# A change to a kernel

A Trainium2 kernel in raw Bass. Each change is traced through the code before it is run; then its result is given, and at the end why.

## The inputs

From the reference program:

~~~python
D_MODEL = 1024
BATCH = 1
SEQ = 512
DEPTH = 1
ROPE_THETA = 10000.0
NORM_EPS = 1e-6
Q_BLOCK = 128
DIFF_HEADS = 4
DIFF_HEAD_DIM = 64
DIFF_V_DIM = 2 * DIFF_HEAD_DIM
DIFF_WIDTH = DIFF_HEADS * DIFF_V_DIM
DIFF_QK_COLS = DIFF_HEADS * 2 * DIFF_HEAD_DIM
MLA_HEADS = 4
MLA_NOPE = 128
MLA_ROPE = 64
MLA_V = 128
MLA_Q_RANK = 384
MLA_KV_RANK = 256
MLA_WIDTH = MLA_HEADS * MLA_V
SPLIT_SIZES = (DIFF_QK_COLS, DIFF_QK_COLS, DIFF_WIDTH, DIFF_WIDTH,
               MLA_Q_RANK, MLA_KV_RANK, MLA_ROPE, MLA_WIDTH,
               D_MODEL, D_MODEL)
IN_COLS = sum(SPLIT_SIZES)
GRID_W = 64
CTX_LEN = 256
N_MIXERS = 2
N_HY_LAYERS = (DEPTH + N_MIXERS - 1) // N_MIXERS
N_ML_LAYERS = DEPTH // N_MIXERS
EPS = 1e-6
SHORT_W = 3
HY_EMB_BANDS = 16
HY_EMB_DIM = 1 + 2 * HY_EMB_BANDS
HY_FILTER_WIDTH = 64
HY_MAX_DECAY = math.log(1e-2) / 0.3
HY_MIN_DECAY = math.log(1e-2) / 1.5
ML_INNER = 2 * D_MODEL
ML_HEADS = 4
ML_HEAD_DIM = ML_INNER // ML_HEADS
ML_QKV_BLOCK = 4
def setup_inputs(seed=0):
    out = dict(first_inputs(seed))
    for name, value in second_inputs(seed + 1).items():
        if name != "x":
            out[name + "_2"] = value
    return out
def setup_inputs(seed=0):
    import zlib
    import numpy as np
    out = dict(_drawn_inputs(seed))
    spreads = {}
    factors = {'diff_lambda_q1': 8.0,
     'diff_lambda_k1': 5.835,
     'diff_lambda_q2': 200.0,
     'diff_lambda_k2': 2.683,
     'diff_subln': 4.235,
     'mla_q_norm': 8.0,
     'mla_kv_norm': 8.0,
     'mod_b_2': 3.383,
     'norm_g_2': 8.0,
     'final_g_2': 19.799,
     'hy_b_in_2': 8.0,
     'hy_sc_b_2': 8.0,
     'hy_f_b1_2': 8.0,
     'hy_f_b2_2': 7.698,
     'hy_f_b3_2': 7.082,
     'hy_freq_2': 8.0,
     'hy_b_out_2': 200.0,
     'ffn_conv_b_2': 59.027}
    for name, (base, spread) in spreads.items():
        noise = np.random.default_rng([zlib.crc32(name.encode()), seed]).standard_normal(out[name].shape)
        drawn = base * np.exp(spread * noise) if base else spread * noise
        out[name] = jnp.asarray(drawn.astype(out[name].dtype))
    for name, factor in factors.items():
        out[name] = (out[name] * factor).astype(out[name].dtype)
    return out
~~~

## The kernel

This version passes the check below. Parts that the changes do not touch are left out, as marked.

~~~python
from contextlib import ExitStack
import math
import numpy as np
import concourse.bass as bass
from concourse import mybir
F32 = mybir.dt.float32
BF16 = mybir.dt.bfloat16
F32R = mybir.dt.float32r
I32 = mybir.dt.int32
ALU = mybir.AluOpType
ACT = mybir.ActivationFunctionType
AX = mybir.AxisListType
P = 128
SEQ, D = 512, 1024
TT = SEQ // P
KD = D // P
NORM_EPS = 1e-6
HEADS = 4
HALF = 32
UNITS = 2 * HEADS
Q_RANK, KV_RANK = 384, 256
KQ, KKV = Q_RANK // P, KV_RANK // P
DIFF_SCALE = 64 ** -0.5
# ... lines 24 to 27 left out
ROWS, COLS = SEQ // 64, 64
# ... lines 29 to 31 left out
FW = 64
# ... lines 33 to 58 left out
for _name, _n in (("ident", P), ("norm_in", KD), ("norm_g1", KD), ("norm_g2", KD), ("q_norm", KQ), ("kv_norm", KKV),
                  ("hy_b_in", 24), ("hy_sc_w", 72), ("hy_sc_b", 24), ("conv_w", 9 * KF), ("conv_b", KF),
                  ("cond", KD), ("mod_b", 4 * KD), ("minus_t", TT), ("f_b", 3), ("freq", 1)):
    SMALL[_name] = slice(_at, _at + _n)
# ... lines 63 to 66 left out
for _name, _n in (("pos_emb", SEQ), ("f_w1", FW), ("f_w2", FW), ("f_w3", 2 * FW)):
    EARLY[_name] = slice(_at, _at + _n)
# ... lines 69 to 72 left out
for _name, _n in (("inv_freq", HALF), ("lam", 4 * 64), ("subln", P)):
    ROWED[_name] = slice(_at, _at + _n)
# ... lines 75 to 81 left out
C_DOWN = C_UP + KF // 2
DOWN_K = (8, 8, 6)
N_CHUNKS = C_DOWN + 2 * len(DOWN_K)
# ... lines 85 to 91 stand in the diff
def build_program(nc, x_d, pos_d, stream_d, mod_d, mod_b_d, small_d, early_d, rowed_d, masks_d,
                  tables_d, deltas_d, rows_d, spill_d, mod_spill_d, out_d):
    ctx = ExitStack()
    sems = {}
    def sem(name):
        if name not in sems:
            sems[name] = ctx.enter_context(nc.semaphore(name))
        return sems[name]
    with ctx:
# ... lines 101 to 119 left out
        hT = sb_twice("hT", [P, KD, SEQ])
        ring = sb_twice("ring", [P, RING, SLOT])
        mod_g = sb("mod_g", [P, 2, D])
        row = sb_twice("row", [P, D])
        small = sb("small", [P, N_SMALL])
        pos_sb = sb("pos_sb", [P, TT], I32)
        masks = sb("masks", [P, 2, P], BF16)
        stat = sb("stat", [P, 96])
        sums = sb("sums", [P, 64])
# ... lines 129 to 132 left out
        bank = [ctx.enter_context(nc.psum_tensor(f"bank{i}", [P, 512], F32))[:, :] for i in range(8)]
        def at(kb, n, tiles=None):
            ap = arena[:, int(kb * 256):int(kb * 256) + n]
            return ap if tiles is None else ap.rearrange("p (a b) -> p a b", a=tiles)
        ident = small[:, SMALL["ident"]]
        def sm(name, i, parts=P):
# ... lines 139 to 145 stand in the diff
        kn = at(32, 2048, HEADS)
        mv = at(40, 2048, TT)
        qrT = at(48, 1024, 2)
        krT = at(52, 512)
# ... lines 150 to 152 left out
        cqT = at(91, KQ * SEQ, KQ)
        ckv_low = at(65, KKV * SEQ, KKV)
        ckvT = at(71, KKV * SEQ, KKV)
        roped = [at(75, 2048, TT), at(83, 2048, TT)]
        kr2 = at(83, TT * P, TT)
        qr = at(85, 1024, TT)
# ... lines 159 to 169 left out
        o_sq = at(73, 512, TT)
        o_tok = [at(107, 512, TT), at(109, 512, TT)]
        sgd = at(91, KD * SEQ, KD)
        sgm = at(32, KD * SEQ, KD)
# ... lines 174 to 190 left out
        rope_tmp = row[:, SEQ:D]
# ... lines 192 to 216 left out
        x_low = x_sb[:].rearrange("p a (b c) -> p (a b) c", c=SEQ)
# ... lines 218 to 223 left out
        SS, RS, SS_L, RS_L, SS_H, RS_H, SS2, RS2 = 0, 4, 8, 16, 24, 32, 40, 44
        MHALF, ONE, NLAM, CSILU, RNORM = 64, 68, 69, 70, 78
        def st(c, n=1, parts=P):
            return stat[0:parts, c:c + n]
        def chunk(c):
            return ring[:, slot_of(c), :]
        def chunk_landed(eng, c, more=0):
# ... lines 231 to 240 left out
        FIRST_MGATE = len(pieces)
        pieces += [(C_MGATE, j, "fill_done", 4) for j in range(4)]
        FIRST_GATE = len(pieces)
# ... lines 244 to 290 left out
        def score_place(a, i):
            return ((2 + a, 384), (4, 256 * a), (2 + a, 0), (a, 0))[i]
# ... lines 293 to 297 left out
        NORM_BANK = (2, 3)
        N2_BANKS = (1, 2)
# ... lines 300 to 307 stand in the diff
            return {"n1": 1, "lat": 5, "x3_left": 21, "x3": 25, "x4_left": 29, "x4": 33}[name] + i
        def mod_sum(j):
            return mod_back[:, j * P:(j + 1) * P]
        cq_low = chunk(C_UQ)[:, KQ * UQ_W:KQ * UQ_W + KQ * SEQ].rearrange("p (k t) -> p k t", k=KQ)
# ... lines 312 to 319 left out
        def _(sp):
# ... lines 321 to 333 left out
            sp.dma_start(masks[:], masks_d.rearrange("p (a b) -> p a b", a=2)).then_inc(sem("constants_in"), 16)
# ... lines 335 to 344 left out
            with nc.sync.Fori(0, 7, 2) as past:
                for t in range(2):
                    c = C_UP + 2 + t
                    sp.wait_ge(sem("up_done"), 4 * past + 4 * (t + 1))
                    sp.dma_start(chunk(c), stream_d[past + c]).then_inc(sem(f"chunk_landed{slot_of(c)}"), 16)
# ... lines 350 to 356 left out
        def _(pe):
# ... lines 358 to 366 left out
            def product3(out, lefts, rights, start=True, stop=True, terms=((0, 0), (0, 1), (1, 0))):
                passes = [(part(l[i]), part(r[j])) for i, j in terms
                          for l, r in zip(lefts, rights)]
                for n, (l, r) in enumerate(passes):
                    ins = nc.tensor.matmul(out, l, r, start=start and n == 0, stop=stop and n == len(passes) - 1)
                return ins
# ... lines 373 to 376 left out
            def first_tiles(p, low_input, b0, name, tag, readers, turned, between=None, tile_end=None):
                turned(0)
                turned(1)
                for k in range(KD):
                    pe.wait_ge(sem(f"{tag}_high"), k + 1)
                    for i in range(PIECES):
                        low, high = piece_parts(p + i)
                        if k == 0:
                            pe.wait_ge(sem("piece_high"), p + i + 1)
# ... lines 386 to 391 left out
                for i in range(PIECES):
                    low, high = piece_parts(p + i)
                    pe.wait_ge(sem("piece_low"), p + i + 1)
# ... lines 395 to 402 left out
            def split_tile(p, low_input, b, name, out, count):
                pe.wait_ge(sem("piece_low"), p + 1)
                take(b, out, count)
                low, high = piece_parts(p)
                product3(bank[b], [(high[:, k, :], low[:, k, :]) for k in range(KD)],
                         [(hT[:, k, :], low_input[:, k, :]) for k in range(KD)]).then_inc(sem(name), 1)
# ... lines 409 to 421 left out
            def first_chunk():
                for k in range(KD):
                    pe.wait_ge(sem("n1_high"), k + 1)
                    if k % 2 == 0:
                        pe.wait_ge(sem("piece_high"), k // 2 + 1)
# ... lines 427 to 434 left out
                for q in range(PIECES):
                    pe.wait_ge(sem("piece_low"), q + 1)
                    pe.wait_ge(sem("input_split"), low_at("n1", 2 * q + 1))
                    low, high = piece_parts(q)
                    for m in range(TT):
                        tokens = slice(m * P, (m + 1) * P)
                        product3(bank[4 + m], [(hT[:, 2 * q + i, tokens], x_low[:, 2 * q + i, tokens]) for i in range(2)],
                                 [(high[:, i * 512:(i + 1) * 512], low[:, i * 512:(i + 1) * 512]) for i in range(2)],
                                 start=False, stop=q == PIECES - 1, terms=((0, 1), (1, 0))).then_inc(sem("in_done"), 1)
            def project_tokens(p, n_pieces, width, b0, name, held_by, inputs, high_part, low_part, by_tile=0,
                               between=None):
# ... lines 446 to 452 left out
                for q in range(n_pieces - by_tile):
                    pe.wait_ge(sem("piece_low"), p + q + 1)
# ... lines 455 to 461 left out
                if by_tile:
                    pe.wait_ge(sem("piece_low"), p + n_pieces)
# ... lines 464 to 501 left out
            pe.wait_ge(sem("piece_low"), FIRST_UQ + KQ)
            uq = [piece_parts(FIRST_UQ + k) for k in range(KQ)]
            for m in range(TT):
                tokens = slice(m * P, (m + 1) * P)
                take(4 + m, "qr_out", m + 1)
                product3(bank[4 + m][:, 0:256], [(cqT[:, k, tokens], cq_low[:, k, tokens]) for k in range(KQ)],
                         [two_parts(w, None, slice(512, 768)) for w in uq]).then_inc(sem("latq_done"), 1)
            for h in range(HEADS):
                take(4 + h, "qn_out", h + 1)
                product3(bank[4 + h], [two_parts(w, None, slice(h * P, (h + 1) * P)) for w in uq],
                         [(cqT[:, k, :], cq_low[:, k, :]) for k in range(KQ)]).then_inc(sem("latq_done"), 1)
            pe.wait_ge(sem("lat_low"), KQ + KKV)
            pe.wait_ge(sem("piece_low"), FIRST_UKV + 1)
            ukv = [piece_parts(FIRST_UKV + j) for j in range(2)]
            for h in range(HEADS):
                take(4 + h, "latk_out", h + 1)
                product3(bank[4 + h], [two_parts(ukv[0], k, slice(h * P, (h + 1) * P)) for k in range(KKV)],
                         [(ckvT[:, k, :], ckv_low[:, k, :]) for k in range(KKV)]).then_inc(sem("latk_done"), 1)
            pe.wait_ge(sem("qr_out"), TT)
            for b in range(2):
                take(b, "qrT_out", b + 1)
                turn(b, [qr[:, m, b * P:(b + 1) * P] for m in range(TT)]).then_inc(sem("qr_turned"), 1)
            pe.wait_ge(sem("piece_low"), FIRST_UKV + 2)
            for m in range(TT):
                tokens = slice(m * P, (m + 1) * P)
                take(4 + m, "latk_out", HEADS + m + 1)
                product3(bank[4 + m], [(ckvT[:, k, tokens], ckv_low[:, k, tokens]) for k in range(KKV)],
                         [two_parts(ukv[1], k, slice(0, 512)) for k in range(KKV)]).then_inc(sem("latk_done"), 1)
            pe.wait_ge(sem("constants_in"), 48)
            def scores(u):
# ... lines 532 to 538 stand in the diff
                    pe.wait_ge(sem("qrT_out"), 2)
# ... lines 540 to 567 stand in the diff
                    for k in range(KD):
# ... lines 569 to 582 stand in the diff
                    b = 5 + i % 2
                    pe.wait_ge(sem("probs_ready"), 4 * u + i + 1)
                    take(b, "pT_out", 4 * u + i + 1)
                    turn(b, [p1[:, OFF[i] + j * P:OFF[i] + (j + 1) * P] for j in range(i + 1)]).then_inc(sem("p_turned"), 1)
                def weigh(i):
                    pe.wait_ge(sem("pT_out"), 4 * u + i + 1)
                    v = mv if latent else dv
                    if i == 0:
                        take(7, "o_read", u + 1)
                    product(bank[7][:, i * P:(i + 1) * P],
                            [(pT[i % 2][:, j * P:(j + 1) * P], v[:, j, h * P:(h + 1) * P])
                             for j in range(i + 1)]).then_inc(sem("pv_done"), 1)
                turn_probs(0)
                turn_probs(1)
                weigh(0)
# ... lines 598 to 619 stand in the diff
                if i:
                    pe.wait_ge(sem("net_out"), i)
                else:
# ... lines 623 to 630 stand in the diff
                    net_layer(NET_AFTER.index(i), 4)
            for i in range(2 * KD):
                o = ((qT, kT), (qn, dv))[i // KD]
                d = i % KD
                if d == 0:
                    pe.wait_ge(sem("oT_low"), (HEADS, UNITS)[i // KD])
                if i % 2 == 0:
                    pe.wait_ge(sem("piece_low"), FIRST_PD + i // 2 + 1)
                low, high = piece_parts(FIRST_PD + i // 2)
                c = slice(i % 2 * P, (i % 2 + 1) * P)
                take(d, "merge_out", i + 1)
                product3(bank[d], [(high[:, k, c], low[:, k, c]) for k in range(HEADS)],
                         [(o[0][:, k, :], o[1][:, k, :]) for k in range(HEADS)]).then_inc(sem("merge_done"), 1)
            def modulation(j):
# ... lines 645 to 649 left out
                for c in range(j * KD, (j + 1) * KD):
                    ins = nc.tensor.matmul(bank[3][:, c:c + 1], mod_sum(c), st(ONE), start=True, stop=True)
                ins.then_inc(sem("modc_done"), 1)
                take(2, "modg_out", j + 1)
                nc.tensor.matmul(bank[2], ones_sq, mod_g[:, j // 2, (j % 2) * 512:(j % 2) * 512 + 512],
                                 start=True, stop=True).then_inc(sem("modg_done"), 1)
            def abs_norm(n):
# ... lines 657 to 659 left out
                nc.tensor.matmul(bank[b][0:1, :], st(ONE), abs_sum[n], start=True, stop=True).then_inc(sem("norm_done"), 1)
            def wo_tile(i):
                n, m = i // TT, i % TT
                p, tokens, out = FIRST_WO + PIECES * n, slice(m * P, (m + 1) * P), bank[i % 2]
                lefts, rights = [], []
# ... lines 665 to 670 left out
                if m == 0:
                    for k in range(KD):
                        if n == 0:
                            pe.wait_ge(sem("sgd_high"), k + 1)
                        if k % 2 == 0:
                            pe.wait_ge(sem("piece_high"), p + k // 2 + 1)
                        product3(out, lefts[k:k + 1], rights[k:k + 1], start=k == 0, stop=False, terms=((0, 0),))
                    for low_left in (n, 1 - n):
                        for k in range(KD):
                            if low_left and n == 0:
                                pe.wait_ge(sem("sgd_low"), k + 1)
                            if not low_left and k % 2 == 0:
                                pe.wait_ge(sem("piece_low"), p + k // 2 + 1)
# ... lines 684 to 686 left out
                elif m < TT - 1:
                    product3(out, lefts, rights).then_inc(sem("wo_done"), 1)
# ... lines 689 to 756 left out
            def turn_normed(tag, src, k, banks):
# ... lines 758 to 763 left out
                turn(b, [src[:, m, k * P:(k + 1) * P] for m in range(TT)]).then_inc(sem(f"{tag}_turned"), 1)
# ... lines 765 to 868 left out
            with nc.tensor.Fori(0, 2 * KF - first, 8) as done:
                for t in range(8):
                    i = first + t
                    pe.wait_ge(sem("piece_low"), done + (FIRST_UP + i + 1))
# ... lines 873 to 884 left out
        def _(act):
            def wait(name, count):
                act.wait_ge(sem(name), count)
            def copy(out, in_):
                return nc.scalar.activation(out, in_, ACT.Copy)
            def split_high(p, past=0):
# ... lines 891 to 894 left out
                if p >= PIECES:
                    name, count = piece_done(p - PIECES)
                    wait(name, 2 * past + count)
                low, high = piece_parts(p)
                copy(part(high), low).then_inc(sem("piece_high"), 1)
            squares = [0]
            def square(x, c, name, i, scratch=junk):
# ... lines 902 to 905 left out
                nc.scalar.activation(scratch[:, 0:x.shape[1]], x, ACT.Square, accum_out=st(c)).then_inc(sem("squares_done"), 1)
# ... lines 907 to 912 left out
            for k in range(KD):
                wait("n1_turned", k + 1)
                nc.scalar.activation(part(hT[:, k, :]), bank[k % 4], ACT.Identity, scale=sm("norm_in", k)).then_inc(sem("n1_high"), 1)
                if k in (1, 3):
                    split_high(2 + k // 2)
            nc.scalar.activation(st(CSILU, KD), small[:, SMALL["cond"]], ACT.Silu).then_inc(sem("cond_ready"), 1)
# ... lines 919 to 921 left out
            def net_out(i):
                wait("net_angle", i + 1)
                rows = slice(0, FW if i < 2 else P)
                nc.scalar.activation(net[0][rows, :], net[1][rows, :], ACT.Sin).then_inc(sem("net_out"), 1)
# ... lines 926 to 928 left out
            def input_out(i):
# ... lines 930 to 933 left out
                else:
                    c = LAT_W * (i // 4 - 3)
# ... lines 936 to 947 stand in the diff
            for p in range(4, 15):
                split_high(p)
# ... lines 950 to 974 left out
            for i in range(1 + KQ + KKV):
                wait("lat_turned", i + 1)
                b = bank[i % 4]
                if i == 0:
                    ins = copy(krT, b)
                elif i <= KQ:
                    ins = nc.scalar.activation(part(cqT[:, i - 1, :]), b, ACT.Identity, scale=sm("q_norm", i - 1))
                else:
                    ins = nc.scalar.activation(part(ckvT[:, i - 1 - KQ, :]), b, ACT.Identity, scale=sm("kv_norm", i - 1 - KQ))
                ins.then_inc(sem("lat_out"), 1)
            split_high(FIRST_UKV)
            for h in range(HEADS):
                wait("latq_done", TT + h + 1)
                nc.scalar.activation(qn[:, h, :], bank[4 + h], ACT.Identity, scale=-MLA_SCALE).then_inc(sem("qn_out"), 1)
            split_high(FIRST_UKV + 1)
            for h in range(HEADS):
                wait("latk_done", h + 1)
                copy(kn[:, h, :], bank[4 + h]).then_inc(sem("latk_out"), 1)
            for b in range(2):
                wait("qr_turned", b + 1)
                nc.scalar.activation(qrT[:, b, :], bank[b], ACT.Identity, scale=-MLA_SCALE).then_inc(sem("qrT_out"), 1)
            for m in range(TT):
                wait("latk_done", HEADS + m + 1)
                copy(mv[:, m, :], bank[4 + m]).then_inc(sem("latk_out"), 1)
                split_high(FIRST_MGATE + m)
            def exps(u):
# ... lines 1001 to 1007 stand in the diff
                        wait("probs_ready", 4 * u)
                    for i in range(TT):
                        b, c = score_place(a, i)
                        n = (i + 1) * P
                        p = (probs2 if a else probs1[u % 2])[:, OFF[i]:OFF[i] + n]
# ... lines 1013 to 1018 stand in the diff
            def probs_out(u):
                for i in range(TT):
# ... lines 1021 to 1025 left out
            def output_out(u):
                wait("o_turned", u + 1)
                high, whole = (qn, dv) if u >= HEADS else (qT, kT)
                copy(whole[:, u % HEADS, :], bank[6])
                copy(part(high[:, u % HEADS, :]), bank[6]).then_inc(sem("oT_out"), 1)
            exps(0)
            fill_out(0)
            for u in range(UNITS):
# ... lines 1034 to 1039 stand in the diff
                if u:
                    output_out(u - 1)
                if u >= 2:
                    split_high(FIRST_GATE + u - 2)
            act.dma_start(early, early_d).then_inc(sem("early_in"), 16)
            split_high(FIRST_GATE + 6)
            split_high(FIRST_GATE + 7)
            wait("mod_pool_done", MOD_POOL)
            for i in range(12):
                if i - 2 in NET_AFTER:
                    net_out(NET_AFTER.index(i - 2))
                split_high(FIRST_GATE + 8 + i)
                wait("gate_done", i + 1)
                dst = sgd[:, 4 + i, :] if i < 4 else sgm[:, i - 4, :]
                nc.scalar.activation(dst, bank[i % 4], ACT.Sigmoid).then_inc(sem("gate_out"), 1)
                if i == 2:
                    output_out(UNITS - 1)
                    nc.scalar.activation(sgd[:, 0:4, :], sgd[:, 0:4, :], ACT.Sigmoid).then_inc(sem("sgd_ready"), 1)
            act.dma_start(norm_row, rows_d[0:1, :].partition_broadcast(P).rearrange("p a d -> p (a d)")).then_inc(sem("norm_row_in"), 16)
            wait("o_ready", UNITS)
            wait("mod_spilled", 16 * MOD_POOL // 2)
            act.dma_start(bias_row, rows_d[3:4, :]).then_inc(sem("filter_rows_in"), 16)
            wait("gate_done", 12)
# ... lines 1063 to 1085 left out
            def decay_out(i):
# ... lines 1087 to 1089 left out
                nc.scalar.activation(decay[i % 2], deltas[:, n * 512:n * 512 + 512], ACT.Exp,
                                     scale=sm("minus_t", t)).then_inc(sem("decay_ready"), 1)
# ... lines 1092 to 1101 left out
            def modg_copy(j):
                wait("modg_done", j + 1)
                copy(mod_g[:, j // 2, (j % 2) * 512:(j % 2) * 512 + 512], bank[2]).then_inc(sem("modg_out"), 1)
# ... lines 1105 to 1151 left out
            def high_out(tag, s, banks):
                for k in range(KD):
                    wait(f"{tag}_turned", k + 1)
                    nc.scalar.activation(part(hT[:, k, :]), bank[banks[k % len(banks)]], ACT.Identity,
                                         scale=modc[:, (2 * s + 1) * KD + k:(2 * s + 1) * KD + k + 1],
# ... lines 1157 to 1163 left out
            def hy_out(dst, b, tile, name):
                nc.scalar.activation(dst, bank[b], ACT.Identity, scale=sm("hy_sc_w", 24 + tile),
                                     bias=hy_mid[:, tile:tile + 1]).then_inc(sem(name), 1)
                nc.scalar.activation(bank[b], bank[b], ACT.Identity, bias=sm("hy_b_in", tile)).then_inc(sem(name), 1)
# ... lines 1168 to 1243 left out
            def up_step(j, past=0):
                split_high(FIRST_UP + 2 * j + 4, past)
                if j >= 2:
                    wait("hid_out", past + (j - 1))
                    copy(part(hid_highs)[:, past + (j - 2), :], hid[:, past + (j - 2), :]).then_inc(sem("hid_high"), 1)
# ... lines 1249 to 1251 left out
            def silu(j, past=0):
                wait("conv_done", past + j)
# ... lines 1254 to 1267 left out
            def store_left(m):
                wait("x_rs", 2 * TT + m + 1)
                nc.scalar.activation(out_tok[m][:, 0:512], out_tok[m][:, 0:512], ACT.Copy, scale=st(RS_L + m)).then_inc(sem("y_left"), 1)
# ... lines 1271 to 1282 left out
        def _(pool):
            steps = [0]
            def wait(name, count):
                pool.wait_ge(sem(name), count)
            def link(ins):
                steps[0] += 1
                ins.then_inc(sem("pool_step"), 1)
                pool.wait_ge(sem("pool_step"), steps[0])
            def rsqrt(dst, src, n, width, name):
                link(nc.gpsimd.tensor_scalar(st(dst, n), st(src, n), 1.0 / width, NORM_EPS, ALU.mult, ALU.add))
                nc.gpsimd.tensor_tensor(st(dst, n), st(dst, n), st(MHALF, n), ALU.pow).then_inc(sem(name), 1)
# ... lines 1294 to 1296 left out
            def rsqrt_sum(dst, src, left, name):
                link(nc.gpsimd.tensor_scalar(st(dst), st(src), 1.0 / D, st(left), ALU.mult, ALU.add))
                nc.gpsimd.tensor_tensor(st(dst), st(dst), st(MHALF), ALU.pow).then_inc(sem(name), 1)
            link(nc.gpsimd.memset(st(MHALF, 4), -0.5))
            nc.gpsimd.memset(st(ONE), 1.0).then_inc(sem("one_ready"), 1)
# ... lines 1302 to 1307 left out
            def load_dve(j):
                if j == 0:
                    wait("pT_out", 4 * UNITS)
                    wait("pv_done", 4 * UNITS)
                elif j == 1:
                    wait("o_ready", UNITS)
# ... lines 1314 to 1321 left out
            def head_roots(h):
                wait("o_ss", h + 1)
                rsqrt(RS_H + 4 * (h % 2), SS_H + 4 * (h % 2), 4, P, "roots")
# ... lines 1325 to 1328 left out
            cb = st(CSILU, KD).unsqueeze(2).broadcast_to([P, KD, C])
            for j in range(MOD_POOL):
# ... lines 1331 to 1344 left out
                if j == ROOTS_AFTER[0]:
                    latent_roots()
# ... lines 1347 to 1353 stand in the diff
            load_dve(1)
            wait("o_turned", UNITS)
# ... lines 1356 to 1360 left out
            def split_low(p, past=0):
                wait("piece_high", past + (p + 1))
                subtract(*piece_parts(p)).then_inc(sem("piece_low"), 1)
# ... lines 1364 to 1424 left out
            def up_step(j, past=0):
                split_low(FIRST_UP + 2 * j + 4, 2 * past)
                if j >= 2:
                    wait("hid_high", past + (j - 1))
# ... lines 1429 to 1434 left out
            with nc.gpsimd.Fori(0, 13, 4) as past:
                for t in range(4):
                    up_step(2 + t, past)
# ... lines 1438 to 1448 left out
        def _(dve):
            steps = [0]
            V = nc.vector
            def wait(name, count):
                dve.wait_ge(sem(name), count)
            def link(ins):
                steps[0] += 1
                ins.then_inc(sem("dve_step"), 1)
                dve.wait_ge(sem("dve_step"), steps[0])
            def split_low(p):
                wait("piece_high", p + 1)
                low, high = piece_parts(p)
                V.tensor_tensor(part(low), low, part(high), ALU.subtract).then_inc(sem("piece_low"), 1)
            def wrap(r, a, k, quarter):
# ... lines 1463 to 1466 left out
                link(V.scalar_tensor_tensor(out=r, in0=k, scalar=-PI_2, in1=r, op0=ALU.mult, op1=ALU.add))
                link(V.scalar_tensor_tensor(out=r, in0=k, scalar=-PI_3, in1=r, op0=ALU.mult, op1=ALU.add))
# ... lines 1469 to 1476 stand in the diff
            split_low(0)
            for k in range(KD):
                wait("n1_high", k + 1)
                V.scalar_tensor_tensor(out=part(x_low[:, k, :]), in0=bank[k % 4], scalar=sm("norm_in", k), in1=part(hT[:, k, :]),
# ... lines 1481 to 1490 left out
            for i, t in enumerate((sin_t, cos_t)):
                wrap(t, ang, rope_tmp[:, 0:128], i).then_inc(sem("angle_ready"), 1)
# ... lines 1493 to 1496 left out
            prod = rope_tmp[:, 0:128].rearrange("p (a c) -> p a c", a=2)
            link(V.tensor_tensor(prod, lam[:, :, 0, :], lam[:, :, 1, :], ALU.mult))
            V.tensor_reduce(sums[:, 62:64], prod, AX.X, ALU.add).then_inc(sem("lambda_sums"), 1)
# ... lines 1500 to 1509 left out
            def mod_chunk(j):
                C = MOD_DVE_COLS
                wait(f"modw_in{j % 2}", 16 * (MOD_POOL // 2 + j // 2 + 1))
                acc = mod_g[:].rearrange("p a b -> p (a b)")[:, j * C:(j + 1) * C]
                w = modw_dve[j % 2]
                for k in range(KD):
                    ins = V.scalar_tensor_tensor(out=acc, in0=w[:, k, :], scalar=st(CSILU + k), in1=acc, op0=ALU.mult, op1=ALU.add)
                    if k < KD - 1:
                        link(ins)
                ins.then_inc(sem("mod_dve_done"), 1)
# ... lines 1520 to 1533 stand in the diff
                def angles(t):
                    return t.rearrange("p (m one c) -> p m one c", m=TT, one=1)
                src, out = by_pair(lat[:, :, 640:704]), by_pair(kr2[:, :, 0:64])
                t4 = rope_tmp[:, 0:TT * 64].rearrange("p (m two c) -> p m two c", m=TT, two=2)
                V.tensor_tensor(t4[:, :, 0:1], src[:, :, 1:2], angles(nsin_t), ALU.mult)
                link(V.tensor_tensor(t4[:, :, 1:2], src[:, :, 0:1], angles(sin_t), ALU.mult))
                link(V.tensor_tensor(out, src, angles(cos_t).broadcast_to([P, TT, 2, HALF]), ALU.mult))
# ... lines 1541 to 1545 left out
            for i in range(8):
                wait("in_done", in_done_at(i))
                wait("rope_out", i) if i else wait("lambda_sums", 1)
                rope_tile(roped[i // 4][:, i % 4, :], in_bank(i), i % 4, 8).then_inc(sem("rope_out"), 1)
# ... lines 1550 to 1554 left out
            link(V.tensor_scalar(st(NLAM), sums[:, 61:62], sums[:, 60:61], LAMBDA_INIT, ALU.subtract, ALU.subtract))
# ... lines 1556 to 1559 left out
            for s, (a, n) in enumerate(((0, Q_RANK), (Q_RANK, KV_RANK))):
                for m in range(TT):
                    ins = V.tensor_scalar(lat[:, m, a:a + n], lat[:, m, a:a + n], st(RS_L + 4 * s + m), None, ALU.mult)
# ... lines 1563 to 1569 left out
                V.scalar_tensor_tensor(out=part(low[:, k, :]), in0=bank[(i + 1) % 4], scalar=norm, in1=part(high[:, k, :]),
                                       op0=ALU.mult, op1=ALU.subtract).then_inc(sem("lat_low"), 1)
            for m in range(TT):
# ... lines 1573 to 1579 stand in the diff
            sub = rowed[:, ROWED["subln"]].unsqueeze(1).broadcast_to([P, HEADS, P])
            for m in range(TT):
                g = dgate[:, m, :].rearrange("p (h c) -> p h c", h=HEADS)
                V.scalar_tensor_tensor(out=g, in0=g, scalar=1.0 - LAMBDA_INIT, in1=sub, op0=ALU.mult,
                                       op1=ALU.mult).then_inc(sem("dgate_ready"), 1)
            for p in range(FIRST_MGATE, FIRST_GATE):
                split_low(p)
# ... lines 1587 to 1593 stand in the diff
                    return V.tensor_reduce(sums[:, o:o + 1], bank[b][:, c:c + (i + 1) * P], AX.X, ALU.min)
                for i in range(TT):
                    ins = maximum(0, i)
                if not latent:
                    ins = maximum(1, 1)
                ins.then_inc(sem("neg_max"), 1)
                if not latent:
                    for i in (0, 2, 3):
                        ins = maximum(1, i)
                    ins.then_inc(sem("neg_max"), 1)
            def combine(u):
# ... lines 1605 to 1613 left out
                link(V.tensor_scalar(weighted, sums[:, base + 8:base + 12], st(NLAM), None, ALU.mult))
# ... lines 1615 to 1617 left out
                for i in range(TT):
                    s = slice(OFF[i], OFF[i] + (i + 1) * P)
                    V.scalar_tensor_tensor(out=probs1[u % 2][:, s], in0=probs2[:, s], scalar=ratio[:, i:i + 1],
                                           in1=probs1[u % 2][:, s], op0=ALU.mult, op1=ALU.add).then_inc(sem("probs_ready"), 1)
            def output(u):
                base = 32 * (u % 2)
                o = o_tok[u % 2]
                wait("pv_done", 4 * u + 4)
                if u >= 2:
# ... lines 1627 to 1639 stand in the diff
                    link(V.tensor_tensor(o, o, r, ALU.mult))
                    g = dgate
# ... lines 1642 to 1645 left out
            def split_output(u):
                high, low = ((qn, dv) if u >= HEADS else (qT, kT))
# ... lines 1648 to 1652 left out
            for u in range(UNITS):
                if u + 1 < UNITS:
# ... lines 1655 to 1658 left out
                if u + 1 < UNITS:
                    combine(u + 1)
                if u >= 2:
                    split_output(u - 2)
                    split_low(FIRST_GATE + u - 2)
            gate_output(UNITS - 1)
            split_output(UNITS - 2)
            wait("mod_b_in", 16)
            wait("cond_ready", 1)
            for p in range(FIRST_GATE + 6, FIRST_PD + 4):
                split_low(p)
                if p == FIRST_GATE + 9:
                    split_output(UNITS - 1)
# ... lines 1672 to 1677 left out
            wait("gate_out", 12)
# ... lines 1679 to 1748 left out
            def scale_n2(m):
                wait("x2_rs", m + 1)
                wait("x2_ready", m + 1)
                V.tensor_scalar(x_norm[:, m, :], x_sb[:, m, :], st(RS2 + m), None, ALU.mult).then_inc(sem("n2_scaled"), 1)
# ... lines 1753 to 1802 left out
            def halves(ap):
# ... lines 1804 to 1823 left out
            def pointwise(c, beside):
# ... lines 1825 to 1840 left out
                groups = step(V.tensor_tensor(u[:, 1], u[:, 1], bf[:, 0], ALU.add))
# ... lines 1842 to 1923 left out
            V.reciprocal(st(RNORM, KD), bank[2][:, 0:KD]).then_inc(sem("rnorm_read"), 1)
# ... lines 1925 to 1951 left out
            for i in range(2 * TT + 1):
# ... lines 1953 to 1959 left out
                if i > TT:
# ... lines 1961 to 1963 left out
                    V.tensor_scalar(x_norm[:, m, :], x_sb[:, m, :], st(RS + m), None, ALU.mult).then_inc(sem("n3_scaled"), 1)
            input_full("n3", 1, N3_BANKS, hT_low)
            input_low("n3", hT_low)
            def conv_step(j, past=0):
                wait("up_done", 2 * past + (2 * j + 1))
                if j >= 2:
                    wait("hid_out", past + (j - 1))
                out = conv[j % 2].rearrange("p (r c) -> p r c", c=COLS)
                src = bank[2 * j % 8].rearrange("p (r c) -> p r c", c=COLS)
                for t, (dr, dc) in enumerate(TAPS):
# ... lines 1974 to 1977 left out
                    else:
                        dve.wait_ge(sem("tap_added"), 8 * past + (8 * j + t))
# ... lines 1980 to 1984 left out
            def gate_step(j, past=0):
                wait("silu_out", past + (j + 1))
                wait("up_done", 2 * past + (2 * j + 2))
                V.tensor_tensor(hid[:, past + j, :], conv[j % 2], bank[(2 * j + 1) % 8], ALU.mult).then_inc(sem("hid_out"), 1)
# ... lines 1989 to 1996 left out
            for i in range(2 * TT + 1):
# ... lines 1998 to 2007 left out
                if i > TT:
                    m = i - TT - 1
                    wait("x_rs", 2 * TT + m + 1)
                    V.tensor_scalar(out_tok[m][:, 512:D], out_tok[m][:, 512:D], st(RS_L + m), None, ALU.mult).then_inc(sem("y_ready"), 1)
# ... lines 2012 to 2026 left out
    both = np.stack([np.cos(angle), np.sin(angle)])
# ... lines 2028 to 2033 left out
def kernel(**inputs):
# ... lines 2035 to 2063 left out
    for half in (0, FW):
        stream[C_FOUT, half:half + FW, 0:2 * D] = a["hy_f_wout_2"][0]
    hy = a["hy_w_in_2"][0]
    for c in range(4):
        tiles = [8 + 2 * c, 16 + 2 * c, 9 + 2 * c, 17 + 2 * c]
# ... lines 2069 to 2104 left out
    for half in (0, FW):
# ... lines 2106 to 2113 left out
    masks = np.zeros((P, 2, P), f32)
    masks[:, 0, :] = np.eye(P)
    masks[:, 1, :] = np.where(np.arange(P)[None, :] > np.arange(P)[:, None], MASKED, 0.0)
    rows = np.stack([a["norm_final"], a["hy_b_out_2"][0], a["final_g_2"], a["hy_bias_2"][0]])
# ... lines 2118 to 2132 left out
~~~

## The check

Each version is built for the chip and then run in the instruction-level simulator with its race detector on. The run must end, and the outputs must be finite and agree with the reference within bounds. A version can fail by a data race, a semaphore race, a deadlock, NaN or inf, wrong values, a read of memory that it has not written, or a refusal by the build. The simulator fills memory that was never written with NaN and refuses most reads of bytes that still belong to an earlier tile. The race detector takes semaphore waits and drains, with what follows from them, as order. Queue order serves between TensorE's matmuls and transposes, except in the row-tile case below; on another engine it does not order a compute instruction's write after an earlier compute instruction's read, whatever the distance. It also counts as data races, when nothing orders them, two engines on one PSUM bank and 32-partition quadrant, reads included; two matmuls from different row tiles of one tiling mode into one bank and quadrant; and two Pool instructions in which different Q7 cores both read or both write the same 16 partitions, the cores being counted from each operand's start partition. A wait on an engine's compute instruction covers its earlier compute instructions. Most reads of SBUF or PSUM bytes last written under another tensor's name are refused, padding included.

## Change 1, to the kernel above

~~~diff
--- before.py
+++ after.py
@@ -85,7 +85,7 @@
 BY_TOKENS = (C_DQ, C_DK, C_DV, C_LAT0, C_LAT1, C_DGATE, C_MGATE, C_WO0, C_WO1, C_HYO, C_HYO + 1)
 LAT_W = (Q_RANK + KV_RANK + 2 * HALF) // 2
 PIECE = SLOT // 4
-NET_AFTER = (2, 4, 6)
+NET_AFTER = (2, 4, 7)
 PIECES = 4
 def slot_of(c):
     return RING - 1 if c == C_FOUT else (c if c < C_FOUT else c - 1) % (RING - 1)
@@ -139,7 +139,6 @@
             c = SMALL[name].start + i
             return small[0:parts, c:c + 1]
         qT = at(0, 2048, HEADS)
-        q_map = [qT, mod_g[:].rearrange("p a (b c) -> p (a b) c", c=SEQ)]
         kT = at(8, 2048, HEADS)
         dv = at(16, 2048, TT)
         qn = at(24, 2048, HEADS)
@@ -300,8 +299,11 @@
         N3_BANKS = (4, 5, 6, 7)
         def exps_before(u):
             return 8 * min(u, HEADS) + 4 * max(u - HEADS, 0)
-        def scores_at(u):
+        def maxima_at(u):
             return 2 * u + 2 if u < HEADS else 2 * HEADS + u - HEADS + 1
+        def key_half(h, i):
+            at_head = h if i % 2 == 0 else (h - 1) % HEADS
+            return at_head // 2, slice(at_head % 2 * 64, at_head % 2 * 64 + 64)
         def squares_at(name, i):
             if name in ("x1", "x2"):
                 return 13 + 2 * i + (name == "x2")
@@ -532,7 +534,6 @@
                 latent, h = u >= HEADS, u % HEADS
                 if u == 0:
                     pe.wait_ge(sem("qk_out"), 8)
-                    pe.wait_ge(sem("q_cleared"), 2)
                 if u == HEADS:
                     pe.wait_ge(sem("latk_out"), 2 * HEADS)
                     pe.wait_ge(sem("qn_out"), HEADS)
@@ -540,28 +541,38 @@
                 done = exps_before(u + 1)
                 for b in range(5):
                     take(b, "exp_out", done)
-                for a in range(1 if latent else 2):
-                    for i in (0, 2, 3, 1):
-                        if a == 1 and i == 1:
-                            pe.wait_ge(sem("scores_done"), 2 * u + 1)
-                        b, c = score_place(a, i)
-                        n = (i + 1) * P
-                        out = bank[b][:, c:c + n]
-                        q = slice(i * P, (i + 1) * P)
-                        if latent:
-                            half = slice(64 * (h % 2), 64 * (h % 2) + 64)
-                            nc.tensor.matmul(out, qn[:, h, q], kn[:, h, 0:n], start=True, stop=False)
-                            nc.tensor.matmul(out, qrT[half, h // 2, q], krT[half, 0:n], start=False, stop=False)
-                        else:
-                            nc.tensor.matmul(out, q_map[a][:, h, q], kT[:, h, 0:n], start=True, stop=False)
-                        ins = nc.tensor.matmul(bank[b][:, c + i * P:c + n], masks[:, 0, :], masks[:, 1, :],
-                                               start=False, stop=True)
-                    ins.then_inc(sem("scores_done"), 1)
+                halves = [(0, 3), (1, 1), (1, 3), (0, 2), (1, 2), (0, 1), (1, 0), (0, 0)]
+                tiles = [(0, 3), (0, 2), (0, 1), (0, 0)] if latent else halves
+                def place(a, i):
+                    b, c = score_place(a, i)
+                    return bank[b][:, c:c + (i + 1) * P], slice(i * P, (i + 1) * P), slice(0, (i + 1) * P)
+                def opens(a, i):
+                    return i >= 2 or i == 1 and (latent or a == 1)
+                def closes(a, i):
+                    return i == 3 or i == 0 or i == 1 and (latent or a == 0)
+                for a, i in tiles:
+                    out, q, keys = place(a, i)
+                    if latent:
+                        pair, half = key_half(h, i)
+                        nc.tensor.matmul(out, qrT[half, pair, q], krT[half, keys], start=opens(a, i), stop=False)
+                    else:
+                        half = slice(64 * a, 64 * a + 64)
+                        if (a, i) == (0, 1):
+                            pe.wait_ge(sem("half_scored"), u + 1)
+                        ins = nc.tensor.matmul(out, qT[half, h, q], kT[half, h, keys], start=opens(a, i), stop=False)
+                        if (a, i) == (1, 1):
+                            ins.then_inc(sem("half_scored"), 1)
+                for a, i in tiles:
+                    out, q, keys = place(a, i)
+                    if latent:
+                        nc.tensor.matmul(out, qn[:, h, q], kn[:, h, keys], start=False, stop=False)
+                    ins = nc.tensor.matmul(out[:, q], masks[:, 0, :], masks[:, 1, :], start=False, stop=closes(a, i))
+                ins.then_inc(sem("scores_done"), 1)
             def fill(u):
                 b = 5
                 take(b, "fill_out", u + 1)
                 if u < 4:
-                    pe.wait_ge(sem("piece_low"), FIRST_MGATE + 4)
+                    pe.wait_ge(sem("piece_high"), FIRST_MGATE + 4)
                     tokens = slice(u * P, (u + 1) * P)
                     lefts = [(hT[:, k, tokens], x_low[:, k, tokens]) for k in range(KD)]
                     rights = []
@@ -569,14 +580,16 @@
                         low, high = piece_parts(FIRST_MGATE + k // 2)
                         c = slice(512 * (k % 2), 512 * (k % 2) + 512)
                         rights.append((high[:, c], low[:, c]))
-                    ins = product3(bank[b], lefts, rights)
+                    product3(bank[b], lefts, rights, stop=False, terms=((0, 0), (1, 0)))
+                    pe.wait_ge(sem("piece_low"), FIRST_MGATE + 4)
+                    ins = product3(bank[b], lefts, rights, start=False, terms=((0, 1),))
                 else:
                     pe.wait_ge(sem("piece_low"), FIRST_GATE + u - 4 + 1)
                     low, high = piece_parts(FIRST_GATE + u - 4)
                     ins = product3(bank[b], [(high[:, k, :], low[:, k, :]) for k in range(KD)],
                                    [(hT[:, k, :], x_low[:, k, :]) for k in range(KD)])
                 ins.then_inc(sem("fill_done"), 1)
-            def values(u):
+            def values(u, between=None):
                 latent, h = u >= HEADS, u % HEADS
                 p1 = probs1[u % 2]
                 def turn_probs(i):
@@ -598,22 +611,26 @@
                 turn_probs(2)
                 weigh(1)
                 turn_probs(3)
+                if between:
+                    between()
                 weigh(2)
                 weigh(3)
             def turn_output(u):
                 pe.wait_ge(sem("o_ready"), u + 1)
                 take(6, "oT_out", u + 1)
                 turn(6, [o_tok[u % 2][:, m, :] for m in range(TT)]).then_inc(sem("o_turned"), 1)
+            def gate_tile(i):
+                split_tile(FIRST_GATE + 4 + i, x_low, i % 4, "gate_done", "gate_out", i + 1)
             scores(0)
             fill(0)
-            for u in range(UNITS):
-                if u + 1 < UNITS:
-                    scores(u + 1)
+            for u in range(UNITS - 1):
+                scores(u + 1)
                 values(u)
-                if u + 1 < UNITS:
-                    fill(u + 1)
+                fill(u + 1)
                 if u:
                     turn_output(u - 1)
+            values(UNITS - 1, lambda: gate_tile(0))
+            turn_output(UNITS - 2)
             def net_layer(i, b):
                 take(b, "net_read", i + 1)
                 w = early[0:(EMB, FW, FW)[i], EARLY[f"f_w{i + 1}"]]
@@ -623,8 +640,8 @@
                     pe.wait_ge(sem("early_in"), 16)
                 x = early[0:EMB, EARLY["pos_emb"]] if i == 0 else net[0][0:FW, :]
                 nc.tensor.matmul(bank[b][0:w.shape[1], :], w, x, start=True, stop=True).then_inc(sem("net_done"), 1)
-            for i in range(12):
-                split_tile(FIRST_GATE + 4 + i, x_low, i % 4, "gate_done", "gate_out", i + 1)
+            for i in range(1, 12):
+                gate_tile(i)
                 if i == 2:
                     turn_output(UNITS - 1)
                 if i in NET_AFTER:
@@ -936,12 +953,8 @@
                     copy(lat[:, m, c:c + LAT_W], in_bank(i)[:, 0:LAT_W]).then_inc(sem("in_out"), 1)
             def qk_out(i):
                 wait("qk_turned", i + 1)
-                if i == 0:
-                    wait("q_cleared", 2)
                 if i < 4:
-                    for a in range(2):
-                        rows = slice(64 * a, 64 * a + 64)
-                        ins = nc.scalar.activation(q_map[a][rows, i, :], bank[i][rows, :], ACT.Identity, scale=-DIFF_SCALE)
+                    ins = nc.scalar.activation(qT[:, i, :], bank[i], ACT.Identity, scale=-DIFF_SCALE)
                 else:
                     ins = copy(kT[:, i - 4, :], bank[i - 4])
                 ins.then_inc(sem("qk_out"), 1)
@@ -1001,7 +1014,7 @@
                 latent = u >= HEADS
                 base = 32 * (u % 2)
                 for a in range(1 if latent else 2):
-                    wait("neg_max", scores_at(u) - (not latent and a == 0))
+                    wait("neg_max", maxima_at(u) - (not latent and a == 0))
                     if a == 0 and u >= 2:
                         wait("p_turned", 4 * (u - 1))
                     if a == 1 and u >= 1:
@@ -1013,6 +1026,14 @@
                         nc.scalar.activation(p, bank[b][:, c:c + n], ACT.Exp, bias=sums[:, base + 4 * a + i:base + 4 * a + i + 1],
                                              scale=-1.0,
                                              accum_out=sums[:, base + 8 + 4 * a + i:base + 9 + 4 * a + i]).then_inc(sem("exp_out"), 1)
+            def output_squares(u):
+                o, c = o_tok[u % 2], SS_H + 4 * (u % 2)
+                wait("o_read", u + 1)
+                if u:
+                    wait("o_ss", u)
+                for m in range(TT):
+                    ins = nc.scalar.activation(o_sq[:, m, :], o[:, m, :], ACT.Square, accum_out=st(c + m))
+                ins.then_inc(sem("o_ss"), 1)
             def fill_out(u):
                 wait("fill_done", u + 1)
                 copy(mgate[:, u, :] if u < 4 else sgd[:, u - 4, :], bank[5]).then_inc(sem("fill_out"), 1)
@@ -1034,6 +1055,8 @@
                 probs_out(u)
                 if u + 1 < UNITS:
                     exps(u + 1)
+                    if u < HEADS:
+                        output_squares(u)
                     fill_out(u + 1)
                 if u == 3:
                     nc.scalar.activation(mgate, mgate, ACT.Silu).then_inc(sem("mgate_ready"), 1)
@@ -1347,7 +1370,6 @@
                 for h in range(HEADS):
                     if j == ROOTS_AFTER[1 + h]:
                         head_roots(h)
-            wait("scores_done", 2 * HEADS)
             link(nc.gpsimd.memset(mod_g[:], 0.0))
             pool.dma_start(mod_g[0:1, :, :].rearrange("p a b -> p (a b)"), mod_b_d).then_inc(sem("mod_b_in"), 16)
             load_dve(0)
@@ -1469,8 +1491,6 @@
                 if quarter:
                     link(V.tensor_scalar(r, r, math.pi / 2, None, ALU.add))
                 return V.tensor_scalar(r, r, PI_BELOW, -PI_BELOW, ALU.min, ALU.max)
-            V.memset(q_map[0][64:P, :, :], 0.0).then_inc(sem("q_cleared"), 1)
-            V.memset(q_map[1][0:64, :, :], 0.0).then_inc(sem("q_cleared"), 1)
             for m in range(TT):
                 wait("roots", m + 1)
                 V.tensor_scalar(x1_norm[:, m, :], x_sb[:, m, :], st(RS + m), None, ALU.mult).then_inc(sem("n1_scaled"), 1)
@@ -1520,14 +1540,17 @@
             def table(t, m, groups, halves):
                 v = t[:, m * HALF:(m + 1) * HALF]
                 return v.unsqueeze(1).broadcast_to([P, groups * halves, HALF])
-            def rope_tile(out, src, m, groups):
+            def rope_tile(out, src, m, groups, past=0):
                 o3 = src.rearrange("p (g c) -> p g c", c=HALF)
                 t3 = rope_tmp[:, 0:groups * 64].rearrange("p (g two c) -> p two g c", two=2, c=HALF)
                 s4 = src.rearrange("p (g two c) -> p two g c", two=2, c=HALF)
                 V.tensor_tensor(t3[:, 0], s4[:, 1], table(nsin_t, m, groups, 1), ALU.mult)
                 link(V.tensor_tensor(t3[:, 1], s4[:, 0], table(sin_t, m, groups, 1), ALU.mult))
                 link(V.tensor_tensor(o3, o3, table(cos_t, m, groups, 2), ALU.mult))
-                return V.tensor_tensor(out, src, rope_tmp[:, 0:groups * 64], ALU.add)
+                n = groups * 64
+                if past:
+                    V.tensor_tensor(out[:, n - past:n], src[:, 0:past], rope_tmp[:, 0:past], ALU.add)
+                return V.tensor_tensor(out[:, 0:n - past], src[:, past:n], rope_tmp[:, past:n], ALU.add)
             def rope_key():
                 def by_pair(t):
                     return t.rearrange("p m (two c) -> p m two c", two=2)
@@ -1573,7 +1596,7 @@
                 wait("latq_done", m + 1)
                 if m:
                     wait("qr_out", m)
-                rope_tile(qr[:, m, :], bank[4 + m][:, 0:256], m, 4).then_inc(sem("qr_out"), 1)
+                rope_tile(qr[:, m, :], bank[4 + m][:, 0:256], m, 4, 64 * (m % 2)).then_inc(sem("qr_out"), 1)
             split_low(FIRST_UKV)
             split_low(FIRST_UKV + 1)
             wait("dgate_out", TT)
@@ -1587,7 +1610,7 @@
             def maxima(u):
                 latent = u >= HEADS
                 base, maps = 32 * (u % 2), 1 if latent else 2
-                wait("scores_done", scores_at(u))
+                wait("scores_done", u + 1)
                 def maximum(a, i):
                     b, c = score_place(a, i)
                     o = base + 4 * a + i
@@ -1627,13 +1650,9 @@
                     wait("o_turned", u - 1)
                 r1 = sums[:, base + 24:base + 28].unsqueeze(2).broadcast_to([P, TT, P])
                 V.tensor_tensor(o, bank[7].rearrange("p (a b) -> p a b", a=TT), r1, ALU.mult).then_inc(sem("o_read"), 1)
-                wait("o_read", u + 1)
-                if u < HEADS:
-                    link(V.tensor_tensor(o_sq, o, o, ALU.mult))
-                    c = SS_H + 4 * (u % 2)
-                    V.tensor_reduce(st(c, 4), o_sq, AX.X, ALU.add).then_inc(sem("o_ss"), 1)
             def gate_output(u):
                 h, o = u % HEADS, o_tok[u % 2]
+                wait("o_read", u + 1)
                 if u < HEADS:
                     wait("roots", TT + 2 + u + 1)
                     r = st(RS_H + 4 * (u % 2), 4).unsqueeze(2).broadcast_to([P, TT, P])
~~~

### Trace

1. The hunks in order.
- `NET_AFTER` (2, 4, 6) becomes (2, 4, 7).
- `q_map` (qT plus a view of `mod_g`) is removed.
- `scores_at` is renamed `maxima_at`; `key_half` is new.
- PE: the `q_cleared` wait goes. `scores` now uses 64-row matmuls into banks 0 to 4, new semaphore `half_scored`, one `scores_done` per unit.
- `fill`: waits `piece_high` first, `piece_low` before the last term.
- `values` gains `between`; `gate_tile(0)` (bank 0) moves inside `values(7)`; the gate loop starts at 1.
- ACT: `qk_out` writes all 128 rows of `qT`; `output_squares` is new (`o_tok`, `o_sq`, `stat`, `o_ss`).
- Pool: `wait("scores_done", 8)` before the `mod_g` memset goes.
- DVE: the `q_cleared` memsets go; `rope_tile` rotates columns by `past`; `maxima` waits `u + 1`; the squares leave `output`; `o_read` wait moves to `gate_output`.

2. Placement of differential tiles. `score_place` gives (0,3) bank 0; (1,1) bank 4 columns 256:512; (1,3) bank 1; (0,2) bank 2 columns 0:384; (1,2) bank 3 columns 0:384; (0,1) bank 4 columns 0:256; (1,0) bank 3 columns 384:512; (0,0) bank 2 columns 384:512. Row tile follows `a`: rows 0:64 or 64:128. Banks 0, 2 see only a=0, banks 1, 3 only a=1. Bank 4 sees both row tiles. (1,1) does `then_inc(sem("half_scored"), 1)`, once per unit u = 0..3, and (0,1) is preceded by `pe.wait_ge(sem("half_scored"), u + 1)`: values 1, 2, 3, 4. That wait orders the one cross-row-tile pair inside a unit. The mask matmuls are full 128-row, a different tiling mode, so queue order serves.

3. Written bits. The Trainium skill, PSUM — Partial Sum Buffer, states that a first matmul clears the bits of the whole bank on the quadrants written, and that a later matmul without the flag overwrites where the bit is clear. `opens` is true for (0,3), (1,1), (1,3), (0,2), (1,2): the first write in each bank. (0,1), (1,0), (0,0) come later on disjoint columns with bits clear, and overwrite. The second loop adds where bits are set. No bank gets a second start inside a unit. Last write per bank in loop two: bank 0 (0,3), bank 1 (1,3), bank 4 (0,1), bank 3 (1,0), bank 2 (0,0); `closes` is true for exactly these.

4. Latent tiles. (0,3) bank 0 opens, (0,2) bank 2 opens, (0,1) bank 4 columns 0:256 opens, (0,0) bank 2 columns 384:512 does not. Could (0,2) and (0,0) use different row tiles in bank 2? Both have even i, so `at_head = h` and the half is the same. (0,3) and (0,1) sit alone in their banks.

5. `key_half` against the rotation. For odd m, `past = 64`, n = 256: `out[:, 192:256]` takes head 0, `out[:, 0:192]` takes heads 1, 2, 3. Head h lies at position (h − 1) % 4. `qrT[:, b, m tokens]` is the turn of `qr[:, m, b*128:(b+1)*128]`, so position p gives pair p // 2, rows 64·(p % 2). h=0, i=1: p=3, pair 1, rows 64:128, head 0. h=3, i=3: p=2, pair 1, rows 0:64, head 3. Token tile m equals query tile i, so the parity agrees. `krT` serves every head by either half already (old `half = 64 * (h % 2)` with one shared rope key), so both halves hold the key. The two final adds write disjoint columns, and `qr_out` on the later one covers the earlier.

6. Across units. Bank 2 takes rows 0:64 for u=4, 64:128 for u=5. `take(b, "exp_out", done)` for b in 0..4 stands before each unit; its body is left out, but it waits for exps that follow `scores_done` of the unit before.

7. `scores_done` counts. One increment per unit, on the last matmul; `maxima(u)` waits u + 1: 1 at u=0, 8 at u=7. `neg_max` increments are unchanged and `maxima_at` keeps the old formula. Other waits on `scores_done` could stand in omitted lines; none is printed.

8. Removed waits. `mod_g` no longer holds queries, so the Pool wait guarded matmul reads that no longer exist. No earlier printed user of `mod_g` remains; `mod_chunk` comes after `mod_b_in`. `qT` at(0) no longer gets a memset; ACT writes all rows after `qk_turned`, and PE reads after `qk_out` 8.

9. `output_squares(u)`, u = 0..3. It reads `o_tok[u % 2]` after `wait("o_read", u + 1)`. DVE overwrites `o` in `gate_output(u)` after `roots` reaches 7 + u, which Pool's `head_roots` raises after `wait("o_ss", h + 1)`; the read is therefore finished. `o_sq` reuse between units is ordered by `wait("o_ss", u)`. `st(SS_H + 4*(u%2) + m)` was read by Pool in `head_roots(u-2)`: `o_read` u + 1 follows `wait("o_turned", u - 1)`, which follows `o_ready`, `gate_output(u-2)` and `roots`. The four accumulator outputs go to columns c..c+3, the form of `square`.

10. Does `o_sq` overlap live data? at(73, 512) covers KiB 73 to 75, the end of `ckvT` (71 to 75). Its last readers are the `latk_done` matmuls, which ACT itself waits for up to 8 before `exps(0)`. Reading PE is done before the first write.

11. A cycle through ACT? Order: `probs_out(u)`, `exps(u+1)`, `output_squares(u)`, `fill_out(u+1)`. `o_read` u + 1 needs `pv_done` 4u + 4, which needs `pT_out` from `probs_out(u)`, already issued, and bank 5 freed by `fill_out(u)`, issued one trip earlier. PE's `fill(u+1)` follows `values(u)`. On DVE the lines between `maxima(u+1)` and `combine(u+1)` are left out; `gate_output(UNITS - 1)` after the loop suggests a lag of one, and `o_ss` u precedes `exps(u+1)` on ACT. If `output(u)` precedes `combine(u+1)`, that needs only exps already issued. No cycle shows.

12. `fill` for u < 4. Terms (0,0), (1,0) use `r[0]`, the high part, ready at `piece_high`. DVE's `split_low` reads high and rewrites low; read beside read is harmless. Term (0,1) reads low after `piece_low`. One start, one stop.

13. `gate_tile(0)` inside `values(7)`. It needs `piece_low` FIRST_GATE + 5: DVE `split_low(FIRST_GATE + 4)` at u=6, after ACT `split_high` at u=6, which waits `fill_done` of `fill(4)`. All precede `weigh(2)` of unit 7. Bank 0: `probs_ready` 32 was awaited in `turn_probs(3)`, after unit 7's exps. ACT reads it at `gate_done` 1.

14. `NET_AFTER` 7. PE `net_layer(2, 4)` follows tile 7; ACT `net_out(2)` at i=9, inside range(12). Tile 8 needs `split_high(FIRST_GATE + 12)` from i=4. ACT's `split_high` at i=9 (FIRST_GATE + 17) feeds later work. The DVE placement of the network steps is left out.

15. Weighing. No printed line yields a certain fault. The riskiest new access is (0,1) into bank 4 after (1,1) from the other row tile, closed by `pe.wait_ge(sem("half_scored"), u + 1)`. The dropped Pool wait and the omitted DVE order carry the remaining doubt. The forecast is a pass.

Verdict before the run: it passes the check (chance of passing: 66 in 100).

### Result

The version passed the check. It also gave the right result on a Trainium2 chip.

## Why change 1 passed

A near version failed with a data race:

~~~text
PsumBankConflict: PSUM bank conflict (core 0): PE WRITE(bank4) and the earlier PE WRITE(bank4) both use PSUM bank 4, partitions 0-31, and nothing orders them: the earlier instruction is PE instruction #794 and engine PE is only synchronized with PE instructions through #774. PSUM collision: two Tensor Engine matmuls from different row tiles (stationary operands at SBUF partitions 64 and 0, tiling mode 64x128) write the same PSUM bank quadrant (partitions 0-127 and 0-127) without ordering. The PE array runs different row tiles of one tiling mode concurrently; on trn2 this is NRT error 1004 (PSUM_COLLISION) at 4 or more fp32 columns per matmul and silently wrong sums at 1-2 columns.
[cut]
~~~

From that version to this one:

~~~diff
--- before.py
+++ after.py
@@ -547,17 +547,25 @@
                     b, c = score_place(a, i)
                     return bank[b][:, c:c + (i + 1) * P], slice(i * P, (i + 1) * P), slice(0, (i + 1) * P)
+                def opens(a, i):
+                    return i >= 2 or i == 1 and (latent or a == 1)
+                def closes(a, i):
+                    return i == 3 or i == 0 or i == 1 and (latent or a == 0)
                 for a, i in tiles:
                     out, q, keys = place(a, i)
                     if latent:
                         pair, half = key_half(h, i)
-                        nc.tensor.matmul(out, qrT[half, pair, q], krT[half, keys], start=True, stop=False)
+                        nc.tensor.matmul(out, qrT[half, pair, q], krT[half, keys], start=opens(a, i), stop=False)
                     else:
                         half = slice(64 * a, 64 * a + 64)
-                        nc.tensor.matmul(out, qT[half, h, q], kT[half, h, keys], start=True, stop=False)
+                        if (a, i) == (0, 1):
+                            pe.wait_ge(sem("half_scored"), u + 1)
+                        ins = nc.tensor.matmul(out, qT[half, h, q], kT[half, h, keys], start=opens(a, i), stop=False)
+                        if (a, i) == (1, 1):
+                            ins.then_inc(sem("half_scored"), 1)
                 for a, i in tiles:
                     out, q, keys = place(a, i)
                     if latent:
                         nc.tensor.matmul(out, qn[:, h, q], kn[:, h, keys], start=False, stop=False)
-                    ins = nc.tensor.matmul(out[:, q], masks[:, 0, :], masks[:, 1, :], start=False, stop=True)
+                    ins = nc.tensor.matmul(out[:, q], masks[:, 0, :], masks[:, 1, :], start=False, stop=closes(a, i))
                 ins.then_inc(sem("scores_done"), 1)
             def fill(u):
~~~

The riskiest place is bank 4 in a differential unit. `score_place` puts (1,1) at columns 256:512 and (0,1) at columns 0:256 of that bank, with stationary operands from partitions 64 and 0. The rule comes from the message, and the Trainium skill, PSUM — Partial Sum Buffer, agrees: different row tiles of one tiling mode run concurrently and may not write one bank and quadrant unordered. The message names two PE writes to bank 4 from partitions 64 and 0, which in a differential unit can only be (1,1) and (0,1), since banks 0 and 2 take only a=0 and banks 1 and 3 only a=1. `ins.then_inc(sem("half_scored"), 1)` on (1,1) and `pe.wait_ge(sem("half_scored"), u + 1)` before (0,1) order that pair. In its differential units the original kernel needed no wait for row tiles, because `q_map[a][:, h, q]` used all 128 rows.

The near version also had `start=True` on all eight tiles before any mask matmul. By the same page, the second start in banks 2, 3 and 4 clears the first tile's bits, so its mask matmul would overwrite the diagonal block instead of adding (not run; the race came first). `opens` allows one start per bank.

The trace in hindsight. Step 2 decided it, naming the bank 4 pair and the `half_scored` wait; step 3 closed the written bits.

Step 11 holds in "`o_ss` u precedes `exps(u+1)` on ACT": `o_ss` reaches u in `output_squares(u - 1)`, which ACT issues one trip before `exps(u + 1)`.

Steps 6 (body of `take`), 7 (other `scores_done` waits), 11 and 14 (DVE order) rested on left-out lines. Step 5 inferred both halves of `krT` from the old index, and step 8 saw only printed users of `mod_g`. The run settles these doubts: no deadlock, no reported race at the memset, right values, also on the chip.

To carry over. When a 128-row matmul is split into 64-row halves, list for each PSUM bank and quadrant which row tiles of one tiling mode write it and look for a completion wait or an explicit drain between different ones. When tiles sharing a bank and quadrant are opened before their accumulation finishes, check that only the first matmul in that bank and quadrant has `start=True`.
